# A change to a kernel

A Trainium2 kernel in raw Bass. Each change is traced through the code before it is run; then its result is given, and at the end why.

## The inputs

From the reference program:

~~~python
D_MODEL = 1024
BATCH = 1
SEQ = 256
DEPTH = 2
HEAD_DIM = 64
NORM_EPS = 1e-6
NEG = -1e30
N_EVEN = (DEPTH + 1) // 2
N_ODD = DEPTH // 2
A_HEADS = 8
A_PATTERNS = ((128, 1), (512, 4), (2048, 16))
A_WIDTH = A_HEADS * HEAD_DIM
B_HEADS = 8
B_Q_LORA = D_MODEL // 4
B_KV_LORA = D_MODEL // 8
B_NOPE = HEAD_DIM
B_ROPE = HEAD_DIM // 2
B_V = HEAD_DIM
B_QBLOCK = 128
ROPE_THETA = 10000.0
B_WIDTH = B_HEADS * B_V
IN_E_WIDTH = 3 * A_WIDTH + B_Q_LORA + B_KV_LORA + B_ROPE
MIX_E_WIDTH = A_WIDTH + B_WIDTH
C_HEADS = D_MODEL // HEAD_DIM
C_WIDTH = C_HEADS * HEAD_DIM
GRID_W = 64
NA_ROWS = 8
NA_COLS = 16
NA_KEY_COLS = 2 * NA_COLS
D_FF = ((8 * D_MODEL // 3 + 255) // 256) * 256
N_EXPERTS = 8
TOP_K = 2
D_FF_EXPERT = 7 * D_MODEL // 2
kernel_name = "hybrid_dilated_mla_natten_moe_encoder"
_drawn_inputs = setup_inputs
def setup_inputs(seed: int = 0) -> dict:
    key = jax.random.key(seed)
    keys = iter(jax.random.split(key, 32))
    f32 = jnp.float32
    def normal(shape, fan_in):
        return jax.random.normal(next(keys), shape, f32) * (fan_in ** -0.5)
    def gain(shape):
        return 1.0 + 0.05 * jax.random.normal(next(keys), shape, f32)
    return {
        "x": jax.random.normal(next(keys), (BATCH, SEQ, D_MODEL), f32),
        "ln_mix_e": gain((N_EVEN, D_MODEL)),
        "w_in_e": normal((N_EVEN, D_MODEL, IN_E_WIDTH), D_MODEL),
        "mla_q_norm": gain((N_EVEN, B_Q_LORA)),
        "mla_w_uq": normal((N_EVEN, B_Q_LORA, B_HEADS * (B_NOPE + B_ROPE)), B_Q_LORA),
        "mla_kv_norm": gain((N_EVEN, B_KV_LORA)),
        "mla_w_ukv": normal((N_EVEN, B_KV_LORA, B_HEADS * (B_NOPE + B_V)), B_KV_LORA),
        "w_out_e": normal((N_EVEN, MIX_E_WIDTH, D_MODEL), MIX_E_WIDTH),
        "ln_ffn_e": gain((N_EVEN, D_MODEL)),
        "ffn_w_gate": normal((N_EVEN, D_MODEL, D_FF), D_MODEL),
        "ffn_w_up": normal((N_EVEN, D_MODEL, D_FF), D_MODEL),
        "ffn_w_down": normal((N_EVEN, D_FF, D_MODEL), D_FF),
        "ln_mix_o": gain((N_ODD, D_MODEL)),
        "na_w_qkv": normal((N_ODD, D_MODEL, 3 * C_WIDTH), D_MODEL),
        "na_rpb": 0.1 * jax.random.normal(next(keys), (N_ODD, C_HEADS, 2 * NA_ROWS - 1, 2 * NA_COLS - 1), f32),
        "na_w_out": normal((N_ODD, C_WIDTH, D_MODEL), C_WIDTH),
        "ln_ffn_o": gain((N_ODD, D_MODEL)),
        "moe_router": normal((N_ODD, D_MODEL, N_EXPERTS), D_MODEL),
        "moe_w_gate": normal((N_ODD, N_EXPERTS, D_MODEL, D_FF_EXPERT), D_MODEL),
        "moe_w_up": normal((N_ODD, N_EXPERTS, D_MODEL, D_FF_EXPERT), D_MODEL),
        "moe_w_down": normal((N_ODD, N_EXPERTS, D_FF_EXPERT, D_MODEL), D_FF_EXPERT),
        "ln_final": gain((D_MODEL,)),
    }
def setup_inputs(seed=0):
    import zlib
    import numpy as np
    out = dict(_drawn_inputs(seed))
    spreads = {}
    factors = {'mla_q_norm': 4.611,
     'mla_kv_norm': 3.174,
     'ln_mix_o': 4.27,
     'na_rpb': 3.966,
     'ln_ffn_o': 3.456}
    for name, (base, spread) in spreads.items():
        noise = np.random.default_rng([zlib.crc32(name.encode()), seed]).standard_normal(out[name].shape)
        drawn = base * np.exp(spread * noise) if base else spread * noise
        out[name] = __import__('jax').numpy.asarray(drawn.astype(out[name].dtype))
    for name, factor in factors.items():
        out[name] = (out[name] * factor).astype(out[name].dtype)
    return out
~~~

## The kernel

This version passes the check below. Parts that the changes do not touch are left out, as marked.

~~~python
from contextlib import ExitStack
import numpy as np
import concourse.bass as bass
from concourse import mybir
ALU = mybir.AluOpType
ACT = mybir.ActivationFunctionType
F32 = mybir.dt.float32
F32R = mybir.dt.float32r
BF16 = mybir.dt.bfloat16
I32 = mybir.dt.int32
U32 = mybir.dt.uint32
AX_X = mybir.AxisListType.X
P = 128
D = 1024
SEQ = 256
T = SEQ // P
KD = D // P
HALF = 512
# ... lines 19 to 23 left out
QL, KVL, ROPE = 256, 128, 32
# ... lines 25 to 30 left out
UNIT = 2048
# ... lines 32 to 39 left out
U_FFN = U_OUT0 + 4
U_QKV = U_FFN + 3 * FFN_STEPS
U_OUT1 = U_QKV + 12
U_MOE = U_OUT1 + 4
IN_COLS = [(3 * A_W, QL), (3 * A_W + QL, KVL + ROPE)] + [(256 * i, 256) for i in range(6)]
X_TILES = {1: 0, 2: 4, 3: 8, 4: 12}
XN_ROWS = {"na": 2, 4: 4}
BY_HALF = (U_OUT0, U_OUT1)
S_BANK, T_BANK = (0, 1, 2, 7), (3, 6)
# ... lines 49 to 54 stand in the diff
C_ID, C_TRI, C_IOTA, C_ONES = 1152, 1280, 1408, 1664
C_TOK, C_FREE = 1792, 1800
C_ALL = 1802
def constants():
    c = np.zeros((P, C_ALL), np.float32)
    pos = np.arange(SEQ)
# ... lines 61 to 66 left out
    half = ROPE // 2
    freqs = np.float32(10000.0) ** (-np.arange(half, dtype=np.float32) / np.float32(half))
# ... lines 69 to 85 left out
class Unit:
    def __init__(self, s, k=0):
        self.s, self.k = s, k
    def count(self, ahead=0):
        return self.k * RING + (self.s + 1 + ahead)
    def early(self, back):
        return isinstance(self.k, int) and self.s < back
    @property
    def raw(self):
        return self.s % RING
    @property
    def part(self):
        return self.s % PARTS
    def filled(self):
        return self.k * 16 + 16 * (self.s // RING + 1)
def trunk(nc, x, ln_mix_e, w_in_e, mla_q_norm, mla_w_uq, mla_kv_norm, mla_w_ukv, w_out_e,
          ln_ffn_e, ffn_w_gate, ffn_w_up, ffn_w_down, ln_mix_o, na_w_qkv, na_rpb, na_w_out,
          ln_ffn_o, moe_router, moe_w_gate, moe_w_up, moe_w_down, ln_final, gain_cols, tables, out):
    with ExitStack() as ctx:
        def sb(name, shape, dt=F32):
            return ctx.enter_context(nc.sbuf_tensor(name, shape, dt))
        def sem(name):
            return ctx.enter_context(nc.semaphore(name))
        raw = sb("raw", [P, RING, UNIT])
        w_hi = sb("w_hi", [P, PARTS, UNIT], F32R)
# ... lines 111 to 118 stand in the diff
        gain_t = sb("gain_t", [P, 4, KD])
        r_row = sb("r_row", [P, SEQ])
        rq = sb("rq", [P, T])
        lat_gain = sb("lat_gain", [P, QL + KVL])
        router = sb("router", [P, KD, E])
        tab = sb("tab", [P, C_ALL])
        mask_b = sb("mask_b", [P, GRID_W], BF16)
        ident_b = sb("ident_b", [P, P], BF16)
        rank_b = sb("rank_b", [P, 2, P], BF16)
        mask_m = sb("mask_m", [P, T, E], BF16)
        zero_b = sb("zero_b", [P, P], BF16)
        small = sb("small", [P, 77])
        qk_hi = sb("qk_hi", [P, 4096], F32R)
        qk_lo = sb("qk_lo", [P, 4096], F32R)
        arena = sb("arena", [P, 8928])
        banks = ctx.enter_context(nc.psum_tensor("banks", [P, 8, HALF], F32))
        ident = tab[:, C_ID:C_ID + P]
        ones = tab[:, C_ONES:C_ONES + P]
        def part_of(offset, n):
            return arena[:, offset:offset + n]
        def heads_of(w, offset, n, k):
            return w[:, offset:offset + n].rearrange("p (m s) -> p m s", m=k)
        def padded(w, pairs):
            return w[:, 0:2 * SEQ * pairs].rearrange("p (m a s) -> p m a s", a=2, s=SEQ)
        qa_t = [padded(w, AH // 2) for w in (qk_hi, qk_lo)]
        ka_t = [heads_of(w, 2048, 1024, AH // 2) for w in (qk_hi, qk_lo)]
        qc_t = [padded(w, CH // 2) for w in (qk_hi, qk_lo)]
# ... lines 146 to 155 stand in the diff
        kl = part_of(2048, 320).rearrange("p (t c) -> p t c", t=T)
        kvn = part_of(2368, 256).rearrange("p (t c) -> p t c", t=T)
        k_tmp_a = xn[:, 0, :].rearrange("p (i a s) -> p i a s", i=2, a=2)
        k_tmp_c = xn[:].rearrange("p t (i a s) -> p (t i) a s", i=2, a=2)
        diag = xn[:, 1, 0:2 * P].rearrange("p (t c) -> p t c", t=T)
        k_tmp = part_of(2624, 128).rearrange("p (n t c) -> p n t c", n=4, t=T)
        k_pe = part_of(2752, 64).rearrange("p (t c) -> p t c", t=T)
        kvn_t = part_of(2816, 256)
        ukv = part_of(3072, 1024)
        uq = part_of(4096, 1536).rearrange("p (k c) -> p k c", k=2)
        k_tok = part_of(5632, 1536).rearrange("p (t h c) -> p t h c", t=T, h=BH)
        vb = part_of(7168, 1024).rearrange("p (t h c) -> p t h c", t=T, h=BH)
        qn_t = part_of(1024, 512).rearrange("p (k s) -> p k s", k=2)
        q_tmp = part_of(1024, 1024).rearrange("p (n t h c) -> p n t h c", n=4, t=T, h=BH)
        q_tok = part_of(4096, 1536).rearrange("p (t h c) -> p t h c", t=T, h=BH)
        bias_a = [part_of(o, 512) for o in (8192, 3072, 3584, 1024, 1536, 2048, 2560)]
        prob = part_of(4096, 2048).rearrange("p (b s) -> p b s", b=4)
        prob_t = part_of(6144, 1024).rearrange("p (b s) -> p b s", b=2)
# ... lines 174 to 178 left out
        def turned_of(n):
            return turned_c[2 + n % 2] if n < AH else turned_c[n % 4]
        def s_bank(n):
            return S_BANK[n % 3] if n < AH else S_BANK[n % 4]
        vc = part_of(0, 2048).rearrange("p (t c) -> p t c", t=T)
        rpb = [part_of(o, 8 * RPB_RUN).rearrange("p (h f) -> p h f", h=8) for o in (2048, 7168)]
# ... lines 185 to 190 stand in the diff
        y_hi, y_lo = (w[:, T * D:T * D + D] for w in (qk_hi, qk_lo))
        pick = qk_hi[:, 3072:3328].rearrange("p (t s) -> p t s", t=T)
        comb = qk_hi[:, 3328:3584]
        pick_c = part_of(4608, 256).rearrange("p (t s) -> p t s", t=T)
        r = part_of(4864, 256)
        logits = r[:, 0:16].rearrange("p (t e) -> p t e", t=T)
# ... lines 197 to 223 left out
        rstd = small[:, 6:8]
# ... lines 225 to 233 left out
        hi_done, lo_done, used = sem("hi_done"), sem("lo_done"), sem("used")
        tables_in, x_in = sem("tables_in"), [sem("x_in0"), sem("x_in1")]
        gain_in = [sem(f"gain_in{i}") for i in range(5)]
        lat_in, router_in, rpb_in = sem("lat_in"), sem("router_in"), sem("rpb_in")
        tab_b = sem("tab_b")
        ident_in, w0_full, w0_hi, w0_lo = sem("ident_in"), sem("w0_full"), sem("w0_hi"), sem("w0_lo")
        warm_z, diag_ready, row_mm, row_out = sem("warm_z"), sem("diag_ready"), sem("row_mm"), sem("row_out")
        k_scaled = sem("k_scaled")
        rank_in = sem("rank_in")
        lt_mm, lt_out = sem("lt_mm"), sem("lt_out")
# ... lines 244 to 249 stand in the diff
        proj_out, qk_rest = sem("proj_out"), sem("qk_rest")
        lat_zero = sem("lat_zero")
        q_zero = sem("q_zero")
        lat_a, lat_v, lat_p = sem("lat_a"), sem("lat_v"), sem("lat_p")
        bias_step, bias_ready = sem("bias_step"), sem("bias_ready")
# ... lines 255 to 259 left out
        silu_done, hid_done = sem("silu_done"), sem("hid_done")
# ... lines 261 to 291 left out
        def moe_sweep(eng, first, middle, edge, last, sweep, ahead=None):
# ... lines 293 to 307 left out
        def _(sp):
            def load(u, src):
                if not u.early(RING):
                    sp.wait_ge(lo_done, u.count(-RING))
                _, k, n = src.shape
                dst = raw[:, u.raw, 0:k * n].rearrange("p (k n) -> p k n", k=k)
                sp.dma_start(dst, src).then_inc(raw_full[u.raw], 16)
            for t in range(T):
                sp.dma_start(xres[:, t, :], x[0, t * P:(t + 1) * P, :]).then_inc(x_in[t], 16)
            for half, full in enumerate((w0_full, raw_full[0])):
                dst = raw[:, 0, half * UNIT // 2:(half + 1) * UNIT // 2].rearrange("p (k n) -> p k n", k=KD // 2)
                sp.dma_start(dst, w_in[:, 4 * half:4 * half + 4, 3 * A_W:3 * A_W + QL]).then_inc(full, 16)
# ... lines 320 to 375 left out
        def _(act):
            act.dma_start(tab[:, C_ID:C_ID + P], tables[:, C_ID:C_ID + P]).then_inc(ident_in, 16)
            act.dma_start(gain_t[:], gain_cols.rearrange("p (n k) -> p n k", n=4)).then_inc(gain_in[0], 16)
            def hi(u, n=UNIT):
                act.wait_ge(raw_full[u.raw], u.filled())
                if not u.early(PARTS):
                    act.wait_ge(used, u.count(-PARTS))
                act.copy(w_hi[:, u.part, 0:n], raw[:, u.raw, 0:n]).then_inc(hi_done, 1)
# ... lines 384 to 398 left out
            def turned_hi(q, n, bank):
                for i in range(4):
                    act.wait_ge(t_mm, 4 * q + i + 1)
                    for k in (2 * i, 2 * i + 1):
                        last = act.activation(t_hi[:, k, :], banks[:, bank + i, (k % 2) * SEQ:(k % 2 + 1) * SEQ],
                                              ACT.Copy, scale=gain_t[:, n, k:k + 1])
                    last.then_inc(t_hi_done, 1)
# ... lines 406 to 411 left out
            def split_group_hi(q, g, bank):
                for i in range(2):
                    c = 4 * g + 2 * i
                    act.wait_ge(t_mm, 4 * q + 2 * g + i + 1)
                    act.copy(t_hi[:, c:c + 2, :],
                             banks[:, bank[i], :].rearrange("p (k s) -> p k s", k=2)).then_inc(t_hi_done, 1)
# ... lines 418 to 429 left out
            for i in range(4):
# ... lines 431 to 437 left out
                cut = slice(i * UNIT // 4, (i + 1) * UNIT // 4)
                act.copy(w_hi[:, 0, cut], raw[:, 0, cut]).then_inc(w0_hi if i < 3 else hi_done, 1)
# ... lines 440 to 449 left out
            def in_out(i):
                act.wait_ge(used, U_IN + i + 1)
# ... lines 452 to 481 left out
            act.copy(r_row[:], banks[:, 3, 0:SEQ]).then_inc(row_out, 1)
            act.wait_ge(tables_in, 32)
            act.copy(mask_b[:], tab[:, C_MASK:C_MASK + GRID_W]).then_inc(tab_b, 1)
# ... lines 485 to 488 left out
            act.copy(kvn_t[:], banks[:, 1, 0:SEQ]).then_inc(lat_a, 1)
# ... lines 490 to 508 left out
            def lat_hi(h):
                act.wait_ge(lat_p, 4 + h)
                act.copy(lat_t[0][h][0:BK, :], banks[0:BK, 7, :]).then_inc(lat_a, 1)
# ... lines 512 to 521 left out
            def prob_out(n):
# ... lines 523 to 529 left out
                act.copy(turned_of(n), banks[:, T_BANK[n % 2], :]).then_inc(pt_out, 1)
# ... lines 531 to 543 left out
            split_group_hi(1, 1, (3, 6))
            for i in range(3):
                hi(Unit(U_OUT0 + 3 + i))
            warm(ACT.Sqrt)
            turned_hi(2, 1, 3)
            row_stats(1)
            warm(ACT.Silu)
            hi(Unit(U_FFN + 2))
            act.wait_ge(row_mm, 2)
            act.copy(r_row[:], banks[:, 3, 0:SEQ]).then_inc(row_out, 1)
            for half in range(2):
                for g in range(2):
# ... lines 556 to 576 stand in the diff
            def qkv_out(i):
                act.wait_ge(used, U_QKV + i + 1)
                src = banks[:, 4 + (i % 2 if i >= 8 else i % 4), :].rearrange("p (a b) -> p a b", a=2)
                if i == 0:
                    act.wait_ge(q_zero, 2)
                if i < 4:
                    last = queries(qc_t[0], i, src)
                elif i < 8:
                    act.wait_ge(k_scaled, 2 + i - 3)
                    last = act.copy(kc_t[0][i - 4], k_tmp_c[:, i - 4])
                else:
                    act.wait_ge(rstd_done, 6)
                    for t in range(T):
                        last = act.activation(vc[:, t, 256 * (i - 8):256 * (i - 8) + 256], src[:, t, :], ACT.Copy,
                                              scale=rstd[:, t:t + 1])
                last.then_inc(proj_out, 1)
            for i in range(9):
                hi(Unit(U_QKV + 3 + i))
                if i == 1:
                    act.wait_ge(row_mm, 3)
                    act.copy(r_row[:], banks[:, 3, 0:SEQ]).then_inc(row_out, 1)
# ... lines 598 to 628 left out
            for t in range(T):
                act.activation(part_of(5120 + D * t, D), xres[:, t, :], ACT.Square, accum_out=sums_sq[:, t:t + 1]).then_inc(ss_done, 1)
# ... lines 631 to 650 left out
            def silu(u, bank=4):
                act.wait_ge(used, u.count())
                act.activation(act_g[:], banks[:, bank, :], ACT.Silu, scale=rs_s[:]).then_inc(silu_done, 1)
            def hid_t_hi(s, slot=0):
                act.wait_ge(ht_mm, s + 1)
                act.copy(h_hi[:, slot, :], banks[:, 6, :]).then_inc(h_hi_done, 1)
            def comb_copy(v):
                act.wait_ge(comb_mm, v + 1)
                act.copy(comb[:], banks[:, 7, 0:SEQ]).then_inc(comb_out, 1)
            def y_scaled(u, v, sweep):
                act.wait_ge(used, u.count())
# ... lines 662 to 666 left out
            def y_copy(u):
                act.wait_ge(used, u.count())
                for c in range(2):
                    act.copy(y_hi[:, c * HALF:(c + 1) * HALF], banks[:, c, :]).then_inc(y_out, 1)
# ... lines 671 to 746 left out
        def _(dve):
# ... lines 748 to 751 left out
            def lo(u, n=UNIT):
                dve.wait_ge(hi_done, u.count())
                dve.tensor_tensor(w_lo[:, u.part, 0:n], raw[:, u.raw, 0:n],
                                  w_hi[:, u.part, 0:n].bitcast(F32), ALU.subtract).then_inc(lo_done, 1)
            def norm_apply(n, gain):
                for t in range(T):
                    col = slice(t, t + 1)
                    dve.wait_ge(ss_done, 8 + t + 1)
                    dve.tensor_scalar(mean_sq[:, col], sums_sq[:, col], 1.0 / D, EPS, ALU.mult,
                                      ALU.add).then_inc(ms_done, 1)
                    dve.wait_ge(std_done, 8 + t + 1)
                    dve.reciprocal(rstd[:, col], std[:, col]).then_inc(rstd_done, 1)
                    dve.wait_ge(rstd_done, 2 * n + t + 1)
                    dve.wait_ge(gain_in[n], 16)
                    dve.scalar_tensor_tensor(out=xn[:, t, :], in0=xres[:, t, :], scalar=rstd[:, col],
                                             in1=gain_rows[gain], op0=ALU.mult, op1=ALU.mult).then_inc(xn_ready, 1)
            def turned_lo(q, n, bank):
                for i in range(4):
                    dve.wait_ge(t_hi_done, 4 * q + i + 1)
                    for k in (2 * i, 2 * i + 1):
                        last = dve.scalar_tensor_tensor(
                            out=t_lo[:, k, :], in0=banks[:, bank + i, (k % 2) * SEQ:(k % 2 + 1) * SEQ],
                            scalar=gain_t[:, n, k:k + 1], in1=t_hi[:, k, :].bitcast(F32),
                            op0=ALU.mult, op1=ALU.subtract)
                    last.then_inc(t_lo_done, 1)
            def row_factors(n):
                dve.wait_ge(ss_done, 2 * n + 2)
                dve.tensor_scalar(mean_sq[:], sums_sq[:], 1.0 / D, EPS, ALU.mult, ALU.add).then_inc(ms_done, 2)
                dve.wait_ge(std_done, 2 * n + 2)
                dve.reciprocal(rstd[:], std[:]).then_inc(rstd_done, 2)
# ... lines 782 to 786 left out
            def split_group_lo(q, g, bank):
                for i in range(2):
                    c = 4 * g + 2 * i
                    dve.wait_ge(t_hi_done, 4 * q + 2 * g + i + 1)
                    dve.tensor_tensor(t_lo[:, c:c + 2, :], banks[:, bank[i], :].rearrange("p (k s) -> p k s", k=2),
                                      t_hi[:, c:c + 2, :].bitcast(F32), ALU.subtract).then_inc(t_lo_done, 1)
            def split_t_lo(q):
                for i in range(4):
                    dve.wait_ge(t_hi_done, 4 * q + i + 1)
                    dve.tensor_tensor(t_lo[:, 2 * i:2 * i + 2, :],
                                      banks[:, i, :].rearrange("p (k s) -> p k s", k=2),
                                      t_hi[:, 2 * i:2 * i + 2, :].bitcast(F32), ALU.subtract).then_inc(t_lo_done, 1)
            dve.wait_ge(gain_in[0], 16)
            for i in range(4):
# ... lines 801 to 805 left out
                last.then_inc(t_lo_done, 1)
                dve.wait_ge(w0_hi if i < 3 else hi_done, i + 1 if i < 3 else 1)
                cut = slice(i * UNIT // 4, (i + 1) * UNIT // 4)
                dve.tensor_tensor(w_lo[:, 0, cut], raw[:, 0, cut], w_hi[:, 0, cut].bitcast(F32),
                                  ALU.subtract).then_inc(w0_lo if i < 3 else lo_done, 1)
            dve.wait_ge(ss_done, 2)
            dve.tensor_scalar(mean_sq[:], sums_sq[:], 1.0 / D, EPS, ALU.mult, ALU.add).then_inc(ms_done, 2)
            dve.tensor_copy(ident_b[:], ident).then_inc(tab_b, 1)
            dve.wait_ge(std_done, 2)
            dve.reciprocal(rstd[:], std[:]).then_inc(rstd_done, 2)
# ... lines 816 to 842 left out
            def k_scale(i):
                dve.wait_ge(used, U_IN + i + 1)
                dve.wait_ge(row_out, 1)
                both = r_row[:].unsqueeze(1).broadcast_to([P, 2, SEQ])
                dve.tensor_tensor(k_tmp_a[:, i - 4], banks[:, 4 + i % 4, :].rearrange("p (a b) -> p a b", a=2), both,
                                  ALU.mult).then_inc(k_scaled, 1)
# ... lines 849 to 852 left out
            dve.tensor_scalar(lat_ms[:, 2:4], lat_ss[:, 2:4], 1.0 / KVL, EPS, ALU.mult, ALU.add).then_inc(lat_v, 1)
# ... lines 854 to 868 left out
            def rope(x1, x2, c, s, tmp, y1, y2, step):
# ... lines 870 to 872 left out
                dve.tensor_tensor(tmp(3), x2, c, ALU.mult).then_inc(lat_v, 1)
                dve.wait_ge(lat_v, step + 1)
                dve.tensor_tensor(y1, tmp(0), tmp(1), ALU.subtract)
                dve.tensor_tensor(y2, tmp(2), tmp(3), ALU.add).then_inc(lat_v, 1)
# ... lines 877 to 906 left out
            def row_max(n, kind, h):
# ... lines 908 to 912 left out
                if kind == "latent":
# ... lines 914 to 916 left out
                    dve.tensor_scalar(neg_max[:, b, :], neg_max[:, b, :], BK ** -0.5, None,
                                      ALU.mult).then_inc(max_ready, 1)
                    return
                if kind == "dilated":
                    dve.wait_ge(bias_ready, h + 1)
                    if n == 0:
                        dve.wait_ge(lo_done, U_IN + 8)
                    for t in range(T):
                        cut = slice(t * SEQ, (t + 1) * SEQ)
# ... lines 926 to 928 left out
                else:
                    for t in range(T):
                        cut = slice(t * SEQ, (t + 1) * SEQ)
# ... lines 932 to 943 left out
            def head_group(g, col):
# ... lines 945 to 948 left out
                for t in range(T):
                    dve.tensor_tensor(
# ... lines 951 to 953 left out
                        ALU.mult).then_inc(xn_ready if g % 2 else heads_out, 1)
# ... lines 955 to 968 left out
            def residual(bank, u):
                dve.wait_ge(used, u + 1)
                for t in range(T):
                    both = xres[:, t, :].rearrange("p (a b) -> p a b", a=2)
                    dve.tensor_tensor(both, both, banks[:, bank + 2 * t:bank + 2 * t + 2, :],
                                      ALU.add).then_inc(x_tile, 1)
            def residual_by_half(n, bank, u, factor=None):
                for c in range(2):
                    if c == 0:
                        dve.wait_ge(half_mm, n)
                    else:
                        dve.wait_ge(used, u + 1)
                    for t in range(T):
                        cols = xres[:, t, c * HALF:(c + 1) * HALF]
                        out_half = banks[:, bank[2 * t + c], :]
                        if factor is None:
                            dve.tensor_tensor(cols, cols, out_half, ALU.add).then_inc(x_tile, 1)
                        else:
                            dve.scalar_tensor_tensor(out=cols, in0=out_half, scalar=factor[:, t:t + 1], in1=cols,
                                                     op0=ALU.mult, op1=ALU.add).then_inc(x_tile, 1)
            for i in range(3):
                lo(Unit(U_OUT0 + 3 + i))
            residual_by_half(1, OUT_BANK, U_OUT0 + 3)
            turned_lo(2, 1, 3)
            row_factors(1)
            lo(Unit(U_FFN + 2))
# ... lines 995 to 1005 stand in the diff
            dve.wait_ge(row_out, 2)
            ffn_dve(Unit(U_FFN), Unit(U_FFN + 1), 0, 0)
            with dve.Fori(0, (FFN_STEPS - 1) // 2) as it:
                for jj in range(2):
                    for i in range(3):
                        lo(Unit(U_FFN + 3 + 3 * jj + i, it))
                    ffn_dve(Unit(U_FFN + 2 + 3 * jj, it), Unit(U_FFN + 3 + 3 * jj, it), it * 2 + (jj + 1),
# ... lines 1013 to 1020 stand in the diff
                dve.wait_ge(proj_out, 12 + u + 1)
                dve.tensor_tensor(kc_t[1][u], k_tmp_c[:, u], kc_t[0][u].bitcast(F32), ALU.subtract).then_inc(qk_rest, 1)
            for i in range(8):
                lo(Unit(U_QKV + 3 + i))
                if i < 4:
                    rest_queries(qc_t, i, 4 + i % 4, 8 + i + 1)
                else:
                    dve.wait_ge(used, U_QKV + i + 1)
                    dve.wait_ge(row_out, 3)
                    dve.tensor_tensor(k_tmp_c[:, i - 4], banks[:, 4 + i % 4, :].rearrange("p (a b) -> p a b", a=2),
                                      r_row[:].unsqueeze(1).broadcast_to([P, 2, SEQ]), ALU.mult).then_inc(k_scaled, 1)
# ... lines 1032 to 1037 left out
            dve.tensor_copy(rank_b[:, 1, :], ones).then_inc(rank_in, 1)
# ... lines 1039 to 1060 left out
            dve.tensor_scalar(mean_sq[:], sums_sq[:], 1.0 / D, EPS, ALU.mult, ALU.add).then_inc(ms_done, 2)
# ... lines 1062 to 1071 left out
            dve.reciprocal(rstd[:], std[:]).then_inc(rstd_done, 2)
# ... lines 1073 to 1082 left out
            dve.tensor_tensor(mask_m[:], one_ab[:, :, 0, :], one_ab[:, :, 1, :], ALU.add).then_inc(route_v, 1)
            dve.tensor_tensor(mask[:], one_ab[:, :, 0, :], one_ab[:, :, 1, :], ALU.add).then_inc(route_m, 1)
            dve.wait_ge(rstd_done, 8)
            dve.tensor_tensor(top_w[:, :, 0], top_w[:, :, 0], rstd[:], ALU.mult).then_inc(route_v, 1)
            dve.tensor_copy(token_in[:, :, 3:4], rstd[:].unsqueeze(2)).then_inc(rs_in, 1)
            dve.wait_ge(route_mm, 2)
            dve.wait_ge(route_m, 1)
            dve.scalar_tensor_tensor(out=place[:], in0=banks[:, 6, 0:16].rearrange("p (t e) -> p t e", t=T),
                                     scalar=1.0, in1=mask[:], op0=ALU.add, op1=ALU.mult).then_inc(route_step, 1)
            dve.wait_ge(route_step, 6)
            dve.tensor_scalar(place[:], place[:], -1.0, None, ALU.add).then_inc(route_v, 1)
# ... lines 1094 to 1100 left out
            dve.tensor_scalar(top_w[:, :, 2], top_w[:, :, 1], 1.0, None, ALU.add).then_inc(route_step, 1)
# ... lines 1102 to 1106 left out
            dve.tensor_tensor(top_w[:, :, 3], top_w[:, :, 1], top_w[:, :, 2], ALU.mult).then_inc(route_step, 1)
# ... lines 1108 to 1116 left out
            def gather_lo(v, sweep):
                for i in range(2):
                    dve.wait_ge(gath_hi, (v - sweep) * 2 + (i - 1))
                    dve.tensor_tensor(t_lo[:, 4 * i:4 * i + 4, 0:P],
                                      banks[:, 2 + i, :].rearrange("p (k s) -> p k s", k=4),
                                      t_hi[:, 4 * i:4 * i + 4, 0:P].bitcast(F32), ALU.subtract).then_inc(gath_lo, 1)
# ... lines 1123 to 1132 left out
            def gated(s, bank=5):
                dve.wait_ge(silu_done, s + (FFN_STEPS + 1))
                dve.scalar_tensor_tensor(out=hid[:], in0=banks[:, bank, :], scalar=rs_s[:], in1=act_g[:],
                                         op0=ALU.mult, op1=ALU.mult).then_inc(hid_done, 1)
            def slot_norm(v, steps):
                dve.wait_ge(hid_done, steps + FFN_STEPS)
# ... lines 1139 to 1145 left out
            def slot_rows(v):
                found = banks[:, 7, SEQ:SEQ + 4]
                dve.wait_ge(idx_mm, v + 1)
                dve.tensor_scalar(free_row[:], found[:, 2:3], tab[:, C_FREE:C_FREE + 1], tab[:, C_FREE + 1:C_FREE + 2],
                                  ALU.mult, ALU.add).then_inc(slot_step, 1)
# ... lines 1151 to 1154 left out
                dve.tensor_tensor(row_next[:], found[:, 0:1], free_row[:], ALU.add).then_inc(idx_ready, 1)
# ... lines 1156 to 1166 left out
            def add_y(v):
                dve.wait_ge(gate_ready, v + 1)
                for i, (t, c) in enumerate(((0, 0), (1, 0), (0, 1), (1, 1))):
# ... lines 1170 to 1173 left out
                    dve.scalar_tensor_tensor(out=cols, in0=banks[:, SCAT_BANK[i], :], scalar=gate_e[:, t:t + 1],
                                             in1=cols, op0=ALU.mult, op1=ALU.add).then_inc(y_add, 1)
# ... lines 1176 to 1256 left out
        def _(pe):
# ... lines 1258 to 1261 left out
            def unit_parts(u, k, n):
                cut = lambda w: w[:, u.part, 0:k * n].rearrange("p (k n) -> p k n", k=k)
                return cut(w_hi), cut(w_lo)
# ... lines 1265 to 1274 left out
            def turn_group(g, bank):
                for i in range(2):
                    for k in range(2):
                        for t in range(T):
                            c = g * HALF + (2 * i + k) * P
                            last = pe.transpose(banks[:, bank[i], (2 * k + t) * P:(2 * k + t + 1) * P],
                                                xn[:, t, c:c + P], ident)
                    last.then_inc(t_mm, 1)
            def columns(u, bank, n, transposed, split=None):
                pe.wait_ge(lo_done, u.count())
                hi_w, lo_w = unit_parts(u, KD, n)
                for m in range(2):
                    cut = slice(m * P, (m + 1) * P)
                    dst = banks[:, bank, m * 256:m * 256 + (256 if transposed else n)]
                    for k in range(KD):
                        if split is not None and m == 0 and k % 2 == 0:
                            pe.wait_ge(t_lo_done, 4 * split + k // 2 + 1)
                        if transposed:
                            last = three(dst, hi_w[:, k, cut], lo_w[:, k, cut], t_hi[:, k, :], t_lo[:, k, :],
                                         k == 0, k == KD - 1)
                        else:
# ... lines 1296 to 1301 stand in the diff
                for i in range(2):
                    for t in range(n_t):
                        for c in range(2):
                            cols = slice(c * HALF, (c + 1) * HALF)
                            last = three(banks[:, bank[2 * t + c], :], lhs_hi(i, t), lhs_lo(i, t),
                                         hi_w[:, i, cols], lo_w[:, i, cols], start and i == 0, stop and i == 1)
                return last
            def rows_by_half(u, bank, lhs_hi, lhs_lo):
                pe.wait_ge(lo_done, u.count())
                hi_w, lo_w = unit_parts(u, 2, D)
                for c in range(2):
                    cols = slice(c * HALF, (c + 1) * HALF)
                    for i in range(2):
                        for t in range(T):
                            last = three(banks[:, bank[2 * t + c], :], lhs_hi(i, t), lhs_lo(i, t),
                                         hi_w[:, i, cols], lo_w[:, i, cols], False, i == 1)
                    if c == 0:
                        last.then_inc(half_mm, 1)
                last.then_inc(used, 1)
            def turn_x(n, bank):
                for c in range(2):
                    for t in range(T):
                        pe.wait_ge(x_tile, 4 * (n - 1) + 2 * c + t + 1)
                        for k in range(4):
                            kk = 4 * c + k
                            last = pe.transpose(banks[:, bank + kk // 2, (2 * (kk % 2) + t) * P:(2 * (kk % 2) + t + 1) * P],
                                                xres[:, t, kk * P:(kk + 1) * P], ident)
                            if t == T - 1 and k % 2 == 1:
                                last.then_inc(t_mm, 1)
# ... lines 1331 to 1347 left out
            def first_columns():
                hi_w, lo_w = unit_parts(Unit(0), KD, QL)
                for k in range(KD):
                    if k % 2 == 0:
                        pe.wait_ge(w0_lo if k < 6 else lo_done, k // 2 + 1 if k < 6 else 1)
                        pe.wait_ge(t_lo_done, k // 2 + 1)
                    for m in range(2):
                        cut = slice(m * P, (m + 1) * P)
                        last = three(banks[:, 4 + 3 * m, 0:QL], t_hi[:, k, cut], t_lo[:, k, cut],
                                     hi_w[:, k, :], lo_w[:, k, :], k == 0, k == KD - 1)
                last.then_inc(used, 1)
            def spread_rows(n):
                pe.wait_ge(diag_ready, n)
                pe.wait_ge(tables_in, 32)
                for t in range(T):
                    last = pe.matmul(banks[:, 3, t * P:(t + 1) * P], ones, diag[:, t, :], start=True, stop=True)
                last.then_inc(row_mm, 1)
            def in_proj(i):
                if i == 3:
                    pe.wait_ge(proj_out, 1)
                if i >= 4:
                    pe.wait_ge(proj_out, i - 3)
                    if i >= 6:
                        pe.wait_ge(qk_rest, i - 5)
                columns(Unit(i), 4 + i % 4, IN_COLS[i][1], 2 <= i < 6).then_inc(used, 1)
            first_columns()
            in_proj(1)
            spread_rows(1)
# ... lines 1376 to 1409 left out
            def scores(n, kind, h):
# ... lines 1411 to 1434 left out
                for t in range(T):
                    dst = banks[:, b, t * SEQ:(t + 1) * SEQ]
# ... lines 1437 to 1484 left out
            def out_proj(first, q, units=range(4)):
                for i in units:
                    pe.wait_ge(t_lo_done, 4 * q + i + 1)
                    lhs = [lambda k, t, w=w: w[:, 2 * i + k, t * P:(t + 1) * P] for w in (t_hi, t_lo)]
                    if i == 3 and first in BY_HALF:
                        rows_by_half(Unit(first + i), OUT_BANK, *lhs)
                    else:
                        rows(Unit(first + i), OUT_BANK, *lhs, T, i == 0, i == 3).then_inc(used, 1)
            pe.wait_ge(t_lo_done, 4 * 1 + 2)
            out_proj(U_OUT0, 1, (0,))
            pe.wait_ge(xn_ready, T)
# ... lines 1496 to 1529 stand in the diff
                    pe.wait_ge(qk_rest, 4 + i - 3)
                columns(Unit(U_QKV + i), 4 + i % 4, 256, True, 3 if i == 0 else None).then_inc(used, 1)
                if i == 1:
                    spread_rows(3)
            def value_unit(u):
# ... lines 1535 to 1538 left out
                columns(Unit(U_QKV + 8 + u), 4 + u % 2, 256, False).then_inc(used, 1)
# ... lines 1540 to 1571 left out
            pe.wait_ge(t_lo_done, 4 * 4 + 2)
# ... lines 1573 to 1598 left out
            def gather(v, sweep):
                pe.wait_ge(pick_ready, sweep + 1)
                for k in range(KD):
                    dst = banks[:, PAIR_BANK[k // 2], (k % 2) * P:(k % 2 + 1) * P]
# ... lines 1603 to 1622 left out
            def gate_up(base, units, gathered=None, bank=4, between=None, slot=None):
                for i in range(4):
# ... lines 1625 to 1629 left out
                    pe.wait_ge(lo_done, u.count())
                    hi_w, lo_w = unit_parts(u, 4, HALF)
# ... lines 1632 to 1637 left out
                    last.then_inc(used, 1)
            def moe_down(base, units, s, start=False, stop=False, which=(0, 1), slot=0):
                pe.wait_ge(h_hi_done, s + (FFN_STEPS + 1))
                pe.wait_ge(h_lo_done, s + (FFN_STEPS + 1))
                for i in which:
                    u = unit_of(base, *units[i])
                    rows(u, range(4), lambda k, t: h_hi[:, slot, (2 * i + k) * P:(2 * i + k + 1) * P],
                         lambda k, t: h_lo[:, slot, (2 * i + k) * P:(2 * i + k + 1) * P], 1, start and i == 0,
                         stop and i == 1).then_inc(used, 1)
            def turn_hid(s):
                pe.wait_ge(hid_done, s + (FFN_STEPS + 1))
# ... lines 1649 to 1657 left out
            def scatter(v, s):
# ... lines 1659 to 1661 left out
                for i, (t, c) in enumerate(((0, 0), (1, 0), (0, 1), (1, 1))):
# ... lines 1663 to 1665 left out
                    dst, lhs = banks[:, SCAT_BANK[i], :], comb[:, t * P:(t + 1) * P]
                    pe.matmul(dst, lhs, y_hi[:, cols], start=True, stop=False)
                    pe.matmul(dst, lhs, y_lo[:, cols], start=False, stop=True).then_inc(scat_mm, 1)
# ... lines 1669 to 1720 left out
        def _(pool):
# ... lines 1722 to 1742 left out
            for h in range(AH):
# ... lines 1744 to 1750 left out
                pool.tensor_scalar(b, tab[:, C_DIST:C_DIST + 512], 2.0 ** -(h + 1), None, ALU.mult).then_inc(bias_step, 1)
                pool.wait_ge(bias_step, h + 1)
                pool.tensor_tensor(b, b, tab[:, C_LNC:C_LNC + 512], ALU.add).then_inc(bias_ready, 1)
            pool.wait_ge(bias_ready, AH)
            pool.wait_ge(used, U_IN + 8)
# ... lines 1756 to 1765 left out
            def pick_rows(e, v, places):
# ... lines 1767 to 1770 left out
                pool.tensor_copy(place_x.unsqueeze(2), place[:, :, e:e + 1]).then_inc(pickx_step, 1)
# ... lines 1772 to 1782 left out
            def add_rows(v, sweep):
# ... lines 1784 to 1787 left out
                pool.indirect_dma_start(out=sum_d[sweep], out_offset=bass.IndirectOffsetOnAxis(ap=row_s[:], axis=0),
                                        in_=y_tok[:], in_offset=None, compute_op=ALU.add).then_inc(sum_in, 16)
                pool.wait_ge(sum_in, 16 * n + 16)
                pool.engine_nop().then_inc(add_done, 1)
            def experts(sweep):
# ... lines 1793 to 1798 left out
                if sweep:
                    pool.tensor_copy(place_e.unsqueeze(2), place[:, :, 0:1]).then_inc(pick_step, 1)
# ... lines 1801 to 1807 left out
                if not sweep:
                    pool.wait_ge(gain_in[3], 16)
                    for t in range(T):
                        pool.tensor_tensor(xn[:, t, :], xres[:, t, :], gain_rows[1], ALU.mult).then_inc(xg_ready, 1)
# ... lines 1812 to 1820 left out
                pool.tensor_copy(place_e.unsqueeze(2), place[:, :, E - 1:E]).then_inc(pick_step, 1)
# ... lines 1822 to 1825 left out
                pool.tensor_copy(gate_e.unsqueeze(2), gate[:, :, E - 1:E]).then_inc(gate_ready, 1)
# ... lines 1827 to 1854 left out
~~~

## The check

Each version is built for the chip and then run in the instruction-level simulator with its race detector on. The run must end, and the outputs must be finite and agree with the reference within bounds. A version can fail by a data race, a semaphore race, a deadlock, NaN or inf, wrong values, a read of memory that it has not written, or a refusal by the build. The simulator fills memory that was never written with NaN and refuses most reads of bytes that still belong to an earlier tile.

## Change 1, to the kernel above

~~~diff
--- before.py
+++ after.py
@@ -49,6 +49,8 @@
 SCAT_BANK = (6, 7, 2, 3)
 PAIR_BANK = (2, 3, 0, 1)
 OUT_BANK = (0, 1, 2, 7)
+FFN_OUT = (3, 4, 5, 6)
+GATE_BANK, UP_BANK = (0, 1), (2, 7)
 C_DIST, C_LNC = 0, 512
 C_COS, C_SIN = 1024, 1056
 C_MASK = 1088
@@ -111,8 +113,8 @@
         w_lo = sb("w_lo", [P, PARTS, UNIT], F32R)
         xres = sb("xres", [P, T, D])
         xn = sb("xn", [P, T, D])
-        t_hi = sb("t_hi", [P, KD, SEQ], F32R)
-        t_lo = sb("t_lo", [P, KD, SEQ], F32R)
+        t_hl = sb("t_hl", [P, KD, 2, SEQ], F32R)
+        t_hi, t_lo = (t_hl[:, :, i, :] for i in range(2))
         h_hi = sb("h_hi", [P, 2, HALF], F32R)
         h_lo = sb("h_lo", [P, 2, HALF], F32R)
         kc_rest = sb("kc_rest", [P, 2, D], F32R)
@@ -146,10 +148,11 @@
         kc_t = [[(h_hi, h_lo)[u // 2][:, u % 2, :].rearrange("p (a s) -> p a s", a=2) for u in range(4)],
                 [kc_rest[:, u // 2, HALF * (u % 2):HALF * (u % 2) + HALF].rearrange("p (a s) -> p a s", a=2)
                  for u in range(4)]]
+        t_flat = t_hl[:].rearrange("p k a s -> p (k a s)")
         lat_t = [[heads_of(w, 3072, 1024, 2)[:, h, :] for h in range(2)]
-                 + [v.rearrange("p k s -> p (k s)")[:, 512 * h:512 * h + 512] for h in range(4)]
+                 + [t_flat[:, 1024 * h + 512 * i:1024 * h + 512 * i + 512] for h in range(4)]
                  + [hid_w[:, h, :] for h in range(2)]
-                 for w, v, hid_w in ((qk_hi, t_hi, h_hi), (qk_lo, t_lo, h_lo))]
+                 for i, (w, hid_w) in enumerate(((qk_hi, h_hi), (qk_lo, h_lo)))]
         va = part_of(0, 1024).rearrange("p (t c) -> p t c", t=T)
         ql = part_of(1024, 512).rearrange("p (t c) -> p t c", t=T)
         qn = part_of(1536, 512).rearrange("p (t c) -> p t c", t=T)
@@ -185,6 +188,7 @@
         gain_rows = [part_of(7424, D), part_of(3072, D)]
         act_g = part_of(0, 512)
         hid = part_of(512, 512)
+        gate_sum, up_sum, gate_rest, up_rest = (part_of(o, 512) for o in (3072, 3584, 4096, 4608))
         logits_t = hid[0:E, 0:SEQ]
         x_t = part_of(1024, 2048).rearrange("p (k s) -> p k s", k=KD)
         xn_split = [w[:, 0:T * D].rearrange("p (t c) -> p t c", t=T) for w in (qk_hi, qk_lo)]
@@ -244,6 +248,7 @@
         route_m = sem("route_m")
         rs_in, rs_set, xg_ready = sem("rs_in"), sem("rs_set"), sem("xg_ready")
         half_mm, gate_scaled = sem("half_mm"), sem("gate_scaled")
+        gate_read, up_read, rest_copied = sem("gate_read"), sem("up_read"), sem("rest_copied")
         ss_done, ms_done = sem("ss_done"), sem("ms_done")
         std_done, rstd_done, xn_ready = sem("std_done"), sem("rstd_done"), sem("xn_ready")
         t_mm, t_hi_done, t_lo_done = sem("t_mm"), sem("t_hi_done"), sem("t_lo_done")
@@ -556,21 +561,27 @@
                     src = bass.AP(na_rpb.tensor, (8 * g * RPB_R + 5 - half) * RPB_C + NA_COLS - GRID_W,
                                   [[1, GRID_W], [RPB_R * RPB_C, 8], [1, RPB_RUN]])
                     act.dma_start(rpb[g][GRID_W * half:GRID_W * (half + 1)], src).then_inc(rpb_in, 16)
-            def ffn_act(j, jj):
+            def rest_copy(dst, b, u):
+                act.wait_ge(used, u.count())
+                act.copy(dst.rearrange("p (k s) -> p k s", k=2),
+                         banks[:, b[0]:b[1] + 1:b[1] - b[0], SEQ:2 * SEQ]).then_inc(rest_copied, 1)
+            def ffn_act(u_g, u_u, j, jj):
+                rest_copy(gate_rest, GATE_BANK, u_g)
+                rest_copy(up_rest, UP_BANK, u_u)
                 act.wait_ge(gate_scaled, j + 1)
                 act.activation(act_g[:], act_g[:], ACT.Silu).then_inc(silu_done, 1)
                 act.wait_ge(hid_done, j + 1)
                 act.copy(h_hi[:, jj, :], hid[:]).then_inc(h_hi_done, 1)
-            ffn_act(0, 0)
+            ffn_act(Unit(U_FFN), Unit(U_FFN + 1), 0, 0)
             with act.Fori(0, (FFN_STEPS - 1) // 2) as it:
                 for jj in range(2):
                     for i in range(3):
                         hi(Unit(U_FFN + 3 + 3 * jj + i, it))
-                    ffn_act(it * 2 + (jj + 1), (jj + 1) % 2)
+                    ffn_act(Unit(U_FFN + 2 + 3 * jj, it), Unit(U_FFN + 3 + 3 * jj, it), it * 2 + (jj + 1), (jj + 1) % 2)
             for i in range(2):
                 hi(Unit(U_QKV + i))
             warm(ACT.Sqrt)
-            turned_hi(3, 2, 4)
+            turned_hi(3, 2, 0)
             row_stats(2)
             warm(ACT.Exp)
             hi(Unit(U_QKV + 2))
@@ -995,11 +1006,18 @@
             def ffn_dve(u_g, u_u, j, jj):
                 dve.wait_ge(used, u_g.count())
                 both = lambda w: w.rearrange("p (k s) -> p k s", k=2)
-                dve.tensor_tensor(both(act_g), both(banks[:, 7 - 2 * jj, :]),
-                                  r_row[:].unsqueeze(1).broadcast_to([P, 2, SEQ]), ALU.mult).then_inc(gate_scaled, 1)
+                half = lambda b, i: banks[:, b[0]:b[1] + 1:b[1] - b[0], i * SEQ:(i + 1) * SEQ]
+                dve.wait_ge(rest_copied, 2 * j + 1)
+                dve.tensor_tensor(both(gate_sum), half(GATE_BANK, 0), both(gate_rest), ALU.add).then_inc(gate_read, 1)
+                dve.wait_ge(gate_read, j + 1)
+                dve.tensor_tensor(both(act_g), both(gate_sum), r_row[:].unsqueeze(1).broadcast_to([P, 2, SEQ]),
+                                  ALU.mult).then_inc(gate_scaled, 1)
+                dve.wait_ge(used, u_u.count())
+                dve.wait_ge(rest_copied, 2 * j + 2)
+                dve.tensor_tensor(both(up_sum), half(UP_BANK, 0), both(up_rest), ALU.add).then_inc(up_read, 1)
                 dve.wait_ge(silu_done, j + 1)
-                dve.wait_ge(used, u_u.count())
-                dve.tensor_tensor(hid[:], act_g[:], banks[:, 6 - 2 * jj, :], ALU.mult).then_inc(hid_done, 1)
+                dve.wait_ge(up_read, j + 1)
+                dve.tensor_tensor(hid[:], act_g[:], up_sum, ALU.mult).then_inc(hid_done, 1)
                 dve.wait_ge(h_hi_done, j + 1)
                 dve.tensor_tensor(h_lo[:, jj, :], hid[:], h_hi[:, jj, :].bitcast(F32),
                                   ALU.subtract).then_inc(h_lo_done, 1)
@@ -1013,8 +1031,8 @@
                             (jj + 1) % 2)
             lo(Unit(U_QKV))
             lo(Unit(U_QKV + 1))
-            residual_by_half(2, range(4), U_FFN + 32, rstd)
-            turned_lo(3, 2, 4)
+            residual_by_half(2, FFN_OUT, U_FFN + 32, rstd)
+            turned_lo(3, 2, 0)
             row_factors(2)
             lo(Unit(U_QKV + 2))
             def rest_keys(u):
@@ -1296,6 +1314,19 @@
                             last = three(dst, t_hi[:, k, cut], t_lo[:, k, cut], hi_w[:, k, :], lo_w[:, k, :],
                                          k == 0, k == KD - 1)
                 return last
+            def columns_apart(u, bank, split=None):
+                pe.wait_ge(lo_done, u.count())
+                hi_w, lo_w = unit_parts(u, KD, 256)
+                for m in range(2):
+                    cut = slice(m * P, (m + 1) * P)
+                    for k in range(KD):
+                        if split is not None and m == 0 and k % 2 == 0:
+                            pe.wait_ge(t_lo_done, 4 * split + k // 2 + 1)
+                        pe.matmul(banks[:, bank[m], :], hi_w[:, k, cut], t_flat[:, 2 * SEQ * k:2 * SEQ * (k + 1)],
+                                  start=(k == 0), stop=False)
+                        last = pe.matmul(banks[:, bank[m], 0:SEQ], lo_w[:, k, cut], t_hi[:, k, :],
+                                         start=False, stop=(k == KD - 1))
+                return last
             def rows(u, bank, lhs_hi, lhs_lo, n_t, start, stop):
                 pe.wait_ge(lo_done, u.count())
                 hi_w, lo_w = unit_parts(u, 2, D)
@@ -1496,34 +1527,37 @@
             turn_group(1, (3, 6))
             out_proj(U_OUT0, 1, (1, 2, 3))
             turn_x(1, 3)
-            def ffn_gate_up(u_g, u_u, j, jj, split=None):
-                columns(u_g, 7 - 2 * jj, 256, True, split).then_inc(used, 1)
+            def ffn_gate_up(u_g, u_u, j, split=None):
+                if split is None:
+                    pe.wait_ge(gate_read, j)
+                columns_apart(u_g, GATE_BANK, split).then_inc(used, 1)
                 if split is not None:
                     spread_rows(2)
-                columns(u_u, 6 - 2 * jj, 256, True).then_inc(used, 1)
+                else:
+                    pe.wait_ge(up_read, j)
+                columns_apart(u_u, UP_BANK).then_inc(used, 1)
             def ffn_down(u, j, jj, stop=False):
                 pe.wait_ge(h_hi_done, j + 1)
                 pe.wait_ge(h_lo_done, j + 1)
-                rows(u, range(4), lambda k, t: h_hi[:, jj, k * SEQ + t * P:k * SEQ + (t + 1) * P],
+                rows(u, FFN_OUT, lambda k, t: h_hi[:, jj, k * SEQ + t * P:k * SEQ + (t + 1) * P],
                      lambda k, t: h_lo[:, jj, k * SEQ + t * P:k * SEQ + (t + 1) * P], T, False, stop).then_inc(used, 1)
             def clear(bank):
                 return pe.matmul(banks[:, bank, :].rearrange("p (r c) -> p r c", r=4), zero_b[:],
                                  zero_b[:].unsqueeze(1).broadcast_to([P, 4, P]), start=True, stop=False)
-            ffn_gate_up(Unit(U_FFN), Unit(U_FFN + 1), 0, 0, 2)
+            ffn_gate_up(Unit(U_FFN), Unit(U_FFN + 1), 0, 2)
             pe.wait_ge(tab_b, 3)
             pe.wait_ge(row_out, 2)
-            for b in range(4):
+            for b in FFN_OUT:
                 clear(b)
             with pe.Fori(0, (FFN_STEPS - 1) // 2) as it:
                 for jj in range(2):
-                    ffn_gate_up(Unit(U_FFN + 2 + 3 * jj, it), Unit(U_FFN + 3 + 3 * jj, it), it * 2 + (jj + 1),
-                                (jj + 1) % 2)
+                    ffn_gate_up(Unit(U_FFN + 2 + 3 * jj, it), Unit(U_FFN + 3 + 3 * jj, it), it * 2 + (jj + 1))
                     ffn_down(Unit(U_FFN + 4 + 3 * jj, it), it * 2 + jj, jj)
             pe.wait_ge(h_hi_done, FFN_STEPS)
             pe.wait_ge(h_lo_done, FFN_STEPS)
-            rows_by_half(Unit(U_FFN + 32), range(4), lambda k, t: h_hi[:, 0, k * SEQ + t * P:k * SEQ + (t + 1) * P],
+            rows_by_half(Unit(U_FFN + 32), FFN_OUT, lambda k, t: h_hi[:, 0, k * SEQ + t * P:k * SEQ + (t + 1) * P],
                          lambda k, t: h_lo[:, 0, k * SEQ + t * P:k * SEQ + (t + 1) * P])
-            turn_x(2, 4)
+            turn_x(2, 0)
             for i in range(8):
                 if i >= 4:
                     pe.wait_ge(proj_out, 8 + i - 3)
~~~

### Trace

**Step 1, the hunks in order.**
1. Constants: `FFN_OUT = (3, 4, 5, 6)`, `GATE_BANK, UP_BANK = (0, 1), (2, 7)`.
2. `t_hi` and `t_lo` become views of one `t_hl` of [P, 8, 2, 256]. The bytes are unchanged.
3. `lat_t` entries 2 to 5 are recut from `t_flat`, 512 wide.
4. Four arena views of 512 words: `gate_sum` 3072, `up_sum` 3584, `gate_rest` 4096, `up_rest` 4608.
5. Semaphores `gate_read`, `up_read`, `rest_copied`.
6. ACT: `rest_copy` twice per step, and `turned_hi(3, 2, 0)`.
7. DVE: two adds and two more increments per step; `residual_by_half(2, FFN_OUT, ...)`; `turned_lo(3, 2, 0)`.
8. PE: `columns_apart`, with N = 512 moving from `t_flat`.
9. PE: gate/up banks, waits on `gate_read` and `up_read`, the accumulator in `FFN_OUT`, and `turn_x(2, 0)`.

**Step 2, `t_hl` and `lat_t`.** Row k of `t_flat` is [hi k | lo k], 512 words. The last `lat_t` cut is 1024·3 + 512·1 + 512 = 4096, the exact end. Could a latent hi half now lie under a `t_lo` still being read? Entry 2+h covers rows 2h and 2h+1 in both parts together, the same pair of rows as before, so only the owner of each half moves. ACT writes it in `lat_hi` after `act.wait_ge(lat_p, 4 + h)`. The PE lines that raise `lat_p` are left out. The matmuls that read `t_hi` also read `t_lo`, so the point that frees one should free the other. The Trainium skill's TensorE page says matmuls start and complete in program order. The printed lines show no fault.

**Step 3, `columns_apart`.** For m = 0, k = 0: `start=(k == 0)` over bank 0, 512 columns. Columns 0:256 get hi·hi and 256:512 get hi_w·t_lo. The second matmul adds lo_w·t_hi to 0:256 with `start=False`. The skill's PSUM page says `first_mm` clears the bits of the whole bank over the quadrants written, so later adds accumulate correctly. At k = 7 columns 256:512 never see a `stop=True`; the same page says `last_mm` has no observable effect on hardware. N = 512 is one bank, which is legal. The sum of both halves is the three-product result.

**Step 4, PSUM reads.** `banks[:, b[0]:b[1] + 1:b[1] - b[0], ...]` gives 0:2:1 → banks 0, 1 and 2:8:5 → banks 2, 7. The add takes one PSUM input and one SBUF input, which is legal. ACT reads the right half, and DVE reads the left half only after `rest_copied` reaches 2j+1 (gate) or 2j+2 (up). At j = 0 these are 1 and 2; at j = 1 they are 3 and 4. So ACT and DVE do not meet in one bank.

**Step 5, reuse by PE.** At j = 1 PE waits `gate_read` ≥ 1 before banks 0, 1 and `up_read` ≥ 1 before 2, 7; both follow the matching rest copies. At j = 0 there is no such wait, and these banks were `OUT_BANK`: does DVE still read them? `turn_x(1, 3)` waits `x_tile` up to 4, which covers all four reads of `residual_by_half(1, ...)`. That closes it.

**Step 6, clears and the tail.** Clearing banks 3 to 6 comes after `row_out` ≥ 2 (bank 3 copied) and after the `t_lo_done` waits inside the first gate unit (turned reads done). At the end `residual_by_half` reads 3, 5, then 4, 6. `turn_x(2, 0)` writes banks 0, 1 after `x_tile` 5 and 6, and banks 2, 3 after 7 and 8; bank 3 was read at 5. `spread_rows(3)` into bank 3 follows unit 0, which waits for all four `t_lo_done` of split 3. No conflict.

**Step 7, SBUF reuse between steps.** `gate_rest` is rewritten by ACT for j+1 after it has waited `hid_done` ≥ j+1, and DVE read it before that in its own chain. `gate_sum` → `act_g` has `gate_read` between, and `up_sum` → `hid` has `up_read`. No cycle of waits appears: ACT waits on PE `used`, DVE on ACT, and PE on the previous step's DVE.

**Step 8, who else holds arena 3072 to 5120 during the FFN?** Views there: `bias_a` at 3072 and 3584, `ukv`, `uq`, all from the first mixing block and done by then, and `prob` at 4096, which the neighbourhood attention writes after the FFN. There is also `rpb = [part_of(o, 8 * RPB_RUN) ... for o in (2048, 7168)]`. The `RPB_RUN` line is left out, so its size must come from use. Group 0 reaches the word 3072 when 8·RPB_RUN > 1024, that is RPB_RUN > 128. The source pattern is `[[1, GRID_W], [RPB_R * RPB_C, 8], [1, RPB_RUN]]`, beginning at row 5 − half with a column offset of `NA_COLS - GRID_W`. One run must span 64 columns plus 31 words per further relative row. The 256 tokens are 4 grid rows; with two rows per 128-token tile, the relative rows for one half run over six values (row 7 − half − 2 up to 7 − half + 3). That is 5·31 + 64 = 219. The arena length agrees: 7168 + 8·220 = 8928, the declared size. Even four rows need 3·31 + 64 = 157. So group 0 fills roughly 2048 to 3800, over all of `gate_sum` and part of `up_sum`.

**Step 9, when is `rpb[0]` filled?** ACT runs `act.dma_start(rpb[g][...], src).then_inc(rpb_in, 16)` just before `ffn_act` is defined and called, right after the `r_row` copy. Then the first `rest_copy` releases DVE, which does `dve.tensor_tensor(both(gate_sum), ...)` into 3072:3584. Does DVE wait for the load? Its printed waits are `used`, `rest_copied`, `row_out`; none is on `rpb_in`. ACT's issue order does not carry completion: the skill's DMA page says only the full completion semaphore shows the data has landed. So the DMA's writes to `rpb[0]` and DVE's writes to `gate_sum` are unordered on the same bytes.

**Step 10, the consequence beyond order.** Even if the DMA lands first, every FFN step writes the sums over heads 4 to 7 of group 0's bias (word 1024 is inside head 4 at a run near 219), and nothing printed loads it again before the neighbourhood attention. Values would be wrong too.

**Step 11, weighing.** PSUM order, operands and wait counts appear sound. The fault is the placement of `gate_sum` and `up_sum` over `rpb[0]` while its load is in flight. The unordered write is met at FFN step 0, well before wrong scores could reach the output, and the race detector is on. The forecast is a data race, with wrong values as the later consequence. The remaining doubt is the unseen `RPB_RUN`.

Verdict before the run: it fails with a data race (chance of passing: 5 in 100).

### Result

The version failed with a data race.

~~~text
RaceCondition: Single-core race (core 0)
WRITE(arena) without proper synchronization with prior op WRITE(arena) that updates rpb_in to 16, but this WRITE only waited on rpb_in >= 0. The prior op is SDMA packets on HWDGE queue of Activation (qActDynamicHW) engines 0,1,2,3,4,5,6,7,8,9,10,11,12,13,14,15 (#3 on engine 0).
Prior Instruction I-1042 : ACT DMACopy out=[dt.float32@arena_set+2048:[[8928, 64], [219, 8], [1, 219]]] in=[dt.float32@in_na_rpb_set+107:[[1, 64], [465, 8], [1, 219]]] queue=qActDynamicHW mode=Copy oob_is_err=True cce_op=AluOpType.bypass single_packet=False ant_dge_precooked=False  update:S[rpb_in]+=16
Current Instruction I-2338 : DVE TensorTensor wait:S[rest_copied]>=1 out=[dt.float32@arena_set+3072:[[8928, 128], [1, 512]]] in=[dt.float32@banks_set:[[4096, 128], [512, 2], [1, 256]], dt.float32@arena_set+4096:[[8928, 128], [1, 512]]] op=AluOpType.add  update:S[gate_read]++1
~~~

## Trying a fix

Steps 8 to 10 found it: I-1042 fills `rpb[0]`, eight runs of 219 from arena 2048 to 3800, and I-2338 writes `gate_sum` from 3072. `up_sum` at 3584 overlaps too. A wait alone would still lose the bias; the sums need other words.

~~~diff
--- before.py
+++ after.py
@@ -189,5 +189,5 @@
         act_g = part_of(0, 512)
         hid = part_of(512, 512)
-        gate_sum, up_sum, gate_rest, up_rest = (part_of(o, 512) for o in (3072, 3584, 4096, 4608))
+        gate_sum, up_sum, gate_rest, up_rest = (part_of(o, 512) for o in (4096, 4608, 4096, 4608))
         logits_t = hid[0:E, 0:SEQ]
         x_t = part_of(1024, 2048).rearrange("p (k s) -> p k s", k=KD)
~~~

Each add now works in place on its rest copy, in 4096 to 5120, clear of both bias tables. DVE waits for `rest_copied` before adding, and ACT overwrites a copy only after `hid_done`, which follows both reads of the sums. Input and output patterns match exactly, so the overlap is harmless. No space or count is added. The remaining risk is a second fault hidden behind the first, in left-out lines or the recut `lat_t`. Chance of passing: 84 in 100.

The patched version passed the check.

The run confirms that with the sums in place over their rest copies the whole version passes; it was not run on a chip. The patch cures the fault: the writes leave `rpb[0]`, and no wait is added. It gives up separate words for sums and copies, but no overlap, since ACT already waited for `hid_done` before its next copies. No run tested the move of `up_sum` alone.

## Why change 1 failed

The deciding rule is in the Trainium skill's DMA page: only the full completion increment shows that the data has landed. The add waits on `rest_copied` and `used`, and neither carries `rpb_in`.

Before the change the printed FFN lines wrote only `act_g` and `hid` in the arena, words 0 to 1024, so the load could land at any time during the FFN without meeting them.

A chip would likely be harmed (not run): a late load can corrupt the sums, and an early one leaves `rpb[0]` overwritten by every step, with no reload in the printed lines.

The trace in hindsight. Steps 8 and 9 decided it: the run length of 219 words, the reach to 3800, and the missing wait on `rpb_in`. In step 10, "word 1024 is inside head 4" holds, as 4·219 = 876 and 5·219 = 1095, and so does "heads 4 to 7 of group 0's bias".

Step 1's "The bytes are unchanged" is true of the total size only: the rows of `t_hi` and `t_lo` are now interleaved, as step 2 says. Step 8's list of views over 3072 to 5120 is incomplete: it misses `q_tok` at 4096, `gain_rows[1]` at 3072, `pick_c` at 4608 and `r` at 4864, and the last three are used later, so "all from the first mixing block" does not cover every view there.

Step 8's `RPB_RUN` line was left out; the message confirms 219. Step 2 rested on the left-out PE lines that raise `lat_p`; the patched version keeps that recut and passed, which agrees with the step. The second fault of step 10, the overwritten bias, is absent from the patched version, whose sums avoid those words; it was not run apart.

To carry over. When a change places new scratch in a shared arena, compare its word range with every view of that arena, including one being filled by a DMA issued earlier for a later phase, and look for a wait on that DMA's semaphore before the first write. Such a wait orders the writes but does not keep the loaded data, so if a later phase still reads it, the scratch needs other words or the load must come after the scratch's last use.
